# A change to a kernel

A Trainium2 kernel in raw Bass. Each change is traced through the code before it is run; then its result is given, and at the end why.

## The inputs

From the reference program:

~~~python
D_MODEL = 1024
BATCH = 1
SEQ = 512
DEPTH = 1
D_INNER = 2 * D_MODEL
D_ATTN = D_INNER // 2
D_SSM = D_INNER - D_ATTN
SB_HEAD_DIM = 64
SB_HEADS = D_ATTN // SB_HEAD_DIM
SSM_HEAD_DIM = 64
SSM_HEADS = D_SSM // SSM_HEAD_DIM
SSM_GROUPS = 2
SSM_STATE = 128
CONV_WIDTH = 4
SSD_CHUNK = 128
Q_BLOCK = 128
NORM_EPS = 1e-6
D_XBC = D_SSM + 2 * SSM_GROUPS * SSM_STATE
D_PROJ = 4 * D_ATTN + D_XBC + SSM_HEADS + D_SSM
DT_MIN = 1e-3
DT_MAX = 1e-1
DEPTH_2 = 2
ROPE_THETA = 500000.0
D_FF = 4 * D_MODEL
N_EVEN = (DEPTH_2 + 1) // 2
N_ODD = DEPTH_2 // 2
A_HEADS = 8
A_HEAD_DIM = 64
A_WIDTH = A_HEADS * A_HEAD_DIM
A_ROT_DIM = A_HEAD_DIM // 4
IDX_HEADS = 16
IDX_DIM = 64
TOPK_MAX = 256
B_GROUPS = 8
B_GROUP_DIM = 64
B_WIDTH = B_GROUPS * B_GROUP_DIM
CONV_WIDTH_2 = 3
EVEN_COLS = (A_WIDTH, A_WIDTH, A_WIDTH,
             IDX_HEADS * IDX_DIM, IDX_DIM, IDX_HEADS,
             B_WIDTH, B_WIDTH, B_WIDTH)
EVEN_IN_WIDTH = sum(EVEN_COLS)
EVEN_OUT_WIDTH = A_WIDTH + B_WIDTH
def setup_inputs(seed=0):
    out = dict(first_inputs(seed))
    for name, value in second_inputs(seed + 1).items():
        if name != "x":
            out[name + "_2"] = value
    return out
def setup_inputs(seed=0):
    import zlib
    import numpy as np
    out = dict(_drawn_inputs(seed))
    spreads = {}
    factors = {'conv_b': 4.149,
     'norm_mix_post_2': 3.173,
     'norm_ffn_pre_2': 3.345,
     'norm_ffn_post_2': 3.465,
     'odd_q_norm_2': 8.0,
     'odd_kv_norm_2': 4.819}
    for name, (base, spread) in spreads.items():
        noise = np.random.default_rng([zlib.crc32(name.encode()), seed]).standard_normal(out[name].shape)
        drawn = base * np.exp(spread * noise) if base else spread * noise
        out[name] = jnp.asarray(drawn.astype(out[name].dtype))
    for name, factor in factors.items():
        out[name] = (out[name] * factor).astype(out[name].dtype)
    return out
~~~

## The kernel

This version passes the check below. Parts that the changes do not touch are left out, as marked.

~~~python
import math
from contextlib import ExitStack
import concourse.bass as bass
from concourse import mybir
F32 = mybir.dt.float32
F32R = mybir.dt.float32r
I32 = mybir.dt.int32
ACT = mybir.ActivationFunctionType
ALU = mybir.AluOpType
AX = mybir.AxisListType.X
P = 128
SEQ = 512
DM = 1024
TT = SEQ // P
KT = DM // P
# ... lines 16 to 22 left out
H1 = 16
HD = 64
# ... lines 25 to 27 left out
A_H = 8
TOPK = 128
C_H = 16
C_QK = 96
# ... lines 32 to 78 left out
def raw_table(PH):
    count, table = [0] * 4, {}
    def load(key, slot):
        count[slot] += 1
        table[key] = (slot, 16 * count[slot])
# ... lines 84 to 108 left out
def build_program(nc, x, c, w_ada, b_ada, norm_in_gain, w_in, conv_w, conv_b, dt_bias, a_log, d_skip,
# ... lines 110 to 114 left out
    TR = transpose_table()
    RAW = raw_table(PH)
# ... lines 117 to 123 left out
    def S(name):
        if name not in sems:
            sems[name] = ctx.enter_context(nc.semaphore(name))
        return sems[name]
# ... lines 128 to 133 left out
    def at(name, shape, dtype=F32, offset=None):
# ... lines 135 to 173 left out
    row_a = at("row_a", [P, DM])
    row_b = at("row_b", [P, DM])
# ... lines 176 to 178 left out
        return at(name, shape, dtype, offset=A0 + int(kb * KB))
# ... lines 180 to 202 left out
    swapped = at("swapped", [P, 2, 2, SEQ], offset=place["row_a"])
    assert place["row_b"] == place["row_a"] + 4 * KB
# ... lines 205 to 224 left out
    ldm_lo = at("ldm_lo", [P, H1, P], F32R, offset=place["row_a"])
# ... lines 226 to 229 left out
    qk_tm = arena("qk_tm", [P, TT, DM], 16)
# ... lines 231 to 237 left out
    qkt = arena("qkt", [P, KT, SEQ], 78)
# ... lines 239 to 243 left out
    den_wide = [arena(f"den_wide{s}", [P, TT, 2 * HD], 28 + 2 * s) for s in range(2)]
# ... lines 245 to 253 left out
    hid_b = [at("hid_b0", [P, 2, SEQ], offset=place["row_b"]), at("hid_b1", [P, 2, SEQ], offset=place["junk"])]
# ... lines 255 to 263 left out
    q_tm = arena("q_tm", [P, TT, C_H * C_QK], 27)
    kt3 = arena("kt3", [C_QK, C_H, SEQ], 51)
    v3 = arena("v3", [P, TT, DM], 83)
    rtm = arena("rtm", [P, 4, TT * C_H * 16], 0)
    qth = [arena(f"qth{s}", [P, SEQ], 2 * s) for s in range(2)]
    pr3 = [arena("pr30", [P, 1280], 9), arena("pr31", [P, 1280], 16)]
    unused_half = place[f"whi{(PH['wo3'][0] + 1) % 2}"]
    prt3 = [arena("prt30", [P, 1280], 4), arena("prt31", [P, 1280], 21), at("prt32", [P, 1280], offset=unused_half),
            at("prt33", [P, 1280], offset=place["row_a"])]
    den_wide3 = [at("den_wide30", [P, TT, 2 * HD], offset=place["row_a"] + 5 * KB), arena("den_wide31", [P, TT, 2 * HD], 14)]
# ... lines 274 to 277 left out
    PDT = ctx.enter_context(nc.psum_tensor("PDT", [P, 4, SEQ], F32))
    PM = ctx.enter_context(nc.psum_tensor("PM", [P, 4, SEQ], F32))
    PD = [PDT[:, b, :] for b in range(4)]
    PX = [PM, PDT]
# ... lines 282 to 298 left out
    QB_AT = {3: (0, 0), 2: (1, 0), 0: (1, 384), 1: (2, 0)}
# ... lines 300 to 317 left out
    def parted(w, unit, k):
        return w[unit % 2][:, 1024 * k:1024 * k + 1024].rearrange("p (h c d) -> p c h d", c=2, d=HD)
    def halves(w, unit, k):
        return w[unit % 2][:, 1024 * k:1024 * k + 1024].rearrange("p (c h d) -> p c h d", c=2, d=HD)
# ... lines 322 to 339 left out
        after = PH[names[names.index(name) + 1]][1]
# ... lines 341 to 350 left out
    NARROW_BANK = {"dt": 0, "kiw": 1}
    OUT_FIRST = [(0, 0, b) for b in (3, 0, 1, 2)]
    FIRST_OUT = {name: [(name,) + p for p in OUT_FIRST] for name in ("wo2", "wo3")}
    GATE_PIECES = pieces("gates", 3)[16:]
    Z_FIRST = [("z_attn", 0, 0, b) for b in (1, 2, 3, 0)]
    SB_PIECES = pieces("xbc", 3) + pieces("z_ssm", 2) + [("dt", 0, 0, 0)] + Z_FIRST + pieces("z_attn", 1)[4:]
    SCAN_PIECES = pieces("wout_a", 2)
# ... lines 358 to 363 stand in the diff
        return {("z_attn", 0, 0): 0, ("wo2", 0, 0): 2, ("wo3", 0, 0): 2}.get((name, r, h), 3)
    def index_pieces(step):
        pair, t = step // 3, step % 3 + 1
        if t == 1 or (t == 2 and pair in (0, 4)):
            return []
# ... lines 369 to 385 left out
    def head_group(h):
        return TR["heads"][0] + 1 + h + max(0, (h - 4) // 2)
    def den_group(pair):
        if pair < A_H // 2:
            return TR["den2"][0] + pair
        pair -= A_H // 2
        return TR["heads"][0] + 1 + min(C_H, 2 * pair + 6) + pair
    def den_bank(pair):
        return PM[:, 0, :] if pair in (A_H // 2 - 1, (A_H + C_H) // 2 - 1) else PDT[:, 3, :]
# ... lines 395 to 399 left out
    def rotation(view, heads, half, c, s, tmp):
        n = TT * heads * half
        shape = [P, TT, heads, half]
        cb = c[:, :, :].unsqueeze(2).to_broadcast(shape)
        sb = s[:, :, :].unsqueeze(2).to_broadcast(shape)
        x1, x2 = view[:, :, :, 0:half], view[:, :, :, half:2 * half]
# ... lines 406 to 411 left out
    def _(sp):
        def load(dst, src, sem="params"):
            sp.dma_start(dst, src).then_inc(S(sem), 16)
        def unit(u, par, kn, n, src):
            if not isinstance(u, int) or u >= 2:
                sp.wait_ge(S("w_split"), u - 1)
            sp.dma_start(wview(wraw[par], kn, n), src).then_inc(S(f"w_loaded{par}"), 16)
        def columns(name, w, n_chunks, c0, k0=0):
            u0 = PH[name][0]
            def body(i):
                cc = c0 + i * 512 if isinstance(i, int) else sp.snap(i * 512 + c0)
# ... lines 423 to 426 left out
            loop(sp, n_chunks, body)
        def mlp(name, j, tiles):
            u0 = PH[name][0]
            def into(key, src):
                slot = RAW[key][0]
                sp.dma_start(wview(wraw[slot], 4, 512), src).then_inc(S(f"w_loaded{slot}"), 16)
            def up(c, h):
                into(u0 + CHUNKS[c] + h, w1_v[j][:, 4 * h:4 * h + 4, 512 * c:512 * c + 512])
            def down(key, c, h):
                into(key, w2_v[j][:, 4 * c:4 * c + 4, 512 * h:512 * h + 512])
            def split(offset):
                sp.wait_ge(S("w_split"), u0 + offset + 1)
# ... lines 439 to 442 left out
            sp.wait_ge(S("tr_done"), TR[tiles][0] + 8)
# ... lines 444 to 495 left out
        load(prm_c[0:8, :], c.rearrange("a (k p) -> (a k) p", p=P), "params_c")
        load(prm_c[8:32, :], b_ada[0].rearrange("(k p) -> k p", p=P), "params_c")
        load(prm_c[32:40, :], norm_in_gain[0].rearrange("(k p) -> k p", p=P), "params_c")
        def ada(n):
            cc = ADA_COLUMNS[n // 2]
            load(wview(ADA_SLOTS[n if n < 8 else n - 4], 4, 512), w_ada_v[:, 4 * (n % 2):4 * (n % 2) + 4, cc:cc + 512],
# ... lines 502 to 504 left out
        for t in range(TT):
            load(xres[:, t, :], x[0, t * P:(t + 1) * P, :], f"x_loaded{t}")
        for n in range(3):
            ada(n)
        for part, sem in enumerate(("ada_part", "ada_loaded3")):
            load(wview(ADA_SLOTS[3], 4, 512)[:, 2 * part:2 * part + 2, :],
                 w_ada_v[:, 4 + 2 * part:6 + 2 * part, ADA_COLUMNS[1]:ADA_COLUMNS[1] + 512], sem)
# ... lines 512 to 515 left out
        with nc.allow_non_contiguous_dma(reason="512 positions"):
            load(pos_i[:, :], positions_2[0].rearrange("(t p) -> p t", p=P))
        load(prm_a[C_CW:C_CW + 48, :], conv_w[0].rearrange("j (k p) -> (j k) p", p=P))
        load(prm_a[C_CB:C_CB + 12, :], conv_b[0].rearrange("(k p) -> k p", p=P))
        load(prm_a[C_SBG:C_SBG + 8, :], sb_norm_gain[0].rearrange("(k p) -> k p", p=P))
        load(prm_a[C_SSG:C_SSG + 8, :], ssm_norm_gain[0].rearrange("(k p) -> k p", p=P))
        load(prm_b[C_QN:C_QN + 3, :], odd_q_norm_2[0].rearrange("(k p) -> k p", p=P))
        load(prm_b[C_KN:C_KN + 2, :], odd_kv_norm_2[0].rearrange("(k p) -> k p", p=P))
        load(prm_b[C_CW2:C_CW2 + 12, :], even_conv_w_2[0].rearrange("j (k p) -> (j k) p", p=P))
        load(small[:, 0:16], dt_bias[0].partition_broadcast(P))
        load(small[:, 16:32], a_log[0].partition_broadcast(P))
        load(small[:, 32:48], d_skip[0].partition_broadcast(P))
        for h in range(2):
            unit(2 + h, h, 4, 512, w_in_v[:, 4 * h:4 * h + 4, 512:1024])
        sp.wait_ge(S("dve_pieces"), 3)
        ada(8)
        sp.wait_ge(S("dve_pieces"), 4)
        ada(9)
        sp.wait_ge(S("pe_pieces"), 3)
        ada(10)
        sp.wait_ge(S("dve_pieces"), 5)
        ada(11)
        load(row_b[:, :], b_ada[0][2 * DM:3 * DM].partition_broadcast(P), "row_b_loaded")
        columns("k", w_in_v, 2, DM)
        columns("v", w_in_v, 2, 2 * DM)
        def swap_halves(pair):
            if pair >= 2:
                sp.wait_ge(S("sb_z"), 3 * (2 * pair - 2))
            for half in range(2):
                src = qk_sb[HD * half:HD * half + HD, :, pair, :]
                load(swapped[HD - HD * half:2 * HD - HD * half, pair % 2, :, :], src, f"swapped{pair % 2}")
        for b in range(4):
            sp.wait_ge(S(f"bank_free{b}"), PH["v"][1][b])
        swap_halves(0)
        sp.wait_ge(S("gate_made"), 2)
# ... lines 551 to 567 left out
        for n in range(4):
            h = n % 2
            if n == 2:
                sp.wait_ge(S("y_gated"), TT)
                load(xres[:, :, :], x[0].rearrange("(t p) n -> p t n", p=P), "x_loaded0")
                load(row_a[:, :], norm_f_gain.partition_broadcast(P), "row_a_loaded")
            unit(u0 + n, (u0 + h) % 2, 4, 512,
                 w_out_v[:, 8 + 4 * h:12 + 4 * h, 512 * (n // 2):512 * (n // 2) + 512])
        load(row_c[:, :], norm_mix_pre_2[0].partition_broadcast(P), "row_pre")
        columns("qi", w_even_v, 1, 1536)
# ... lines 578 to 585 stand in the diff
        for i, cc in enumerate((2640 + 512, 2640 + 1024, 2640)):
# ... lines 587 to 596 stand in the diff
        load(row_c[:, :], norm_ffn_pre_2[0].partition_broadcast(P), "row_pre")
        mlp("mlp0", 0, "ffn0")
        sp.wait_ge(S("xn_turnable"), TURNABLE["ffn0"] + TT)
        sp.wait_ge(S("part_made"), parts_made(0, 3, P5))
        load(row_c[:, :], norm_mix_pre_2[1].partition_broadcast(P), "row_pre")
# ... lines 602 to 614 left out
        for n in range(4):
            h = n % 2
            if n == 1:
                sp.wait_ge(S("tr_read"), TR["heads"][0] + 1)
                for m, (first, end) in enumerate(K_SPREAD):
                    load(kt3[C_NOPE:C_QK, first:end, :],
                         kt3[C_NOPE:C_QK, 0:1, :].to_broadcast([C_QK - C_NOPE, end - first, SEQ]), f"k_rope_spread{m}")
            unit(u0 + n, (u0 + h) % 2, 4, 512, w_oo_v[:, 4 * h:4 * h + 4, 512 * (n // 2):512 * (n // 2) + 512])
        sp.wait_ge(S("att_out"), (A_H + C_H) // 2)
        load(row_b[:, :], norm_mix_post_2[1].partition_broadcast(P), "row_b_loaded")
        load(row_c[:, :], norm_ffn_pre_2[1].partition_broadcast(P), "row_pre")
        mlp("mlp1", 1, "ffn1")
        sp.wait_ge(S("x_made"), X_MADE["post_ffn0"] + TT)
        load(row_a[:, :], norm_ffn_post_2[1].partition_broadcast(P), "row_a_loaded")
        for t in range(TT):
            sp.wait_ge(S("x_made"), X_MADE["post_ffn1"] + t + 1)
            sp.dma_start(out[0, t * P:(t + 1) * P, :], xres[:, t, :]).then_inc(S("stored"), 16)
        sp.wait_ge(S("stored"), 16 * TT)
    @block.tensor
    def _(pe):
        mm = nc.tensor.matmul
# ... lines 636 to 640 left out
        def tm(bank, n, act, k0, ws, kn, nn, c0, start, stop, t, ready=None):
            hi, lo = act
            wh, wl = wview(whi[ws], kn, nn), wview(wlo[ws], kn, nn)
            for k in range(kn):
# ... lines 645 to 647 left out
                mm(bank, sth, wh[:, k, c0:c0 + n], start=start and k == 0, stop=False)
                mm(bank, sth, wl[:, k, c0:c0 + n], start=False, stop=False)
                last = mm(bank, stl, wh[:, k, c0:c0 + n], start=False, stop=stop and k == kn - 1)
# ... lines 651 to 662 left out
        def two_units(name, first, r, i, stride, feature_major, n=512, ready=None):
# ... lines 664 to 682 left out
        def transposes(name, nk, src, first=0):
            for k in range(first, nk):
                n = TR[name][0] + k
                pe.wait_ge(S("tr_read"), max(TR[name][0], n - 3))
                for t in range(TT):
                    last = nc.tensor.transpose(PM[:, k % 4, t * P:t * P + P], src(t, k), ident[:, :])
                last.then_inc(S("tr_done"), 1)
        def tile_transposes(name, first=0, end=TT):
            for n in range(2 * first, 2 * end):
                t, q = n // 2, n % 2
                pe.wait_ge(S("xn_turnable"), TURNABLE[name] + t + 1)
                pe.wait_ge(S("tr_read"), max(TR[name][0], TR[name][0] + n - 3))
# ... lines 695 to 698 left out
        def last_chunk(name, first, r, tiles, turned):
            u0 = PH[name][0] + first
            def half(b, h):
# ... lines 702 to 705 left out
            for b in range(3):
                half(b, 0)
            unit_wait(u0 + 1)
            full(half(0, 1), 0)
            full(half(1, 1), 1)
            half(3, 0).then_inc(S("w_used"), 1)
            full(half(2, 1), 2)
            tile_transposes(tiles, 0, turned)
            full(half(3, 1), 3)
        def tiles_and_units(tiles, name, n):
            u0 = PH[name][0]
            def high(b, h):
                wh = wview(whi[(u0 + h) % 2], 4, n)
                for k in range(4):
                    rows = slice(b * P, b * P + P)
# ... lines 721 to 730 left out
            for b in range(2):
                pe.wait_ge(S("tr_read"), TR[tiles][0] + 2 * (b + 1))
# ... lines 733 to 745 left out
            for h in range(2):
                for b in (2, 3):
                    if h == 0:
                        pe.wait_ge(S("tr_read"), TR[tiles][0] + 2 * (b + 1))
# ... lines 750 to 756 left out
        def transposed(name, nk):
            pe.wait_ge(S("tr_read"), TR[name][0] + nk)
        def mlp(name, layer, tiles, after):
# ... lines 760 to 772 left out
            def first_up():
                early, late = slice(0, 2 * P), slice(2 * P, 4 * P)
                pe.wait_ge(S("tr_read"), TR[tiles][0] + 4)
# ... lines 776 to 788 left out
                pe.wait_ge(S("tr_read"), TR[tiles][0] + 8)
# ... lines 790 to 799 left out
            def products(p):
                d, base = PAIRED[p], 33 * layer + 8 * p
                def product(n, side, start, ready):
# ... lines 803 to 813 left out
                    def high(t):
                        for k in range(4):
                            rows = slice(t * P, t * P + P)
                            mm(banks[t], part_hi[n][:, k, rows], wh[:, k, :], start=start and k == 0, stop=False,
                               skip_group_check=True)
                            mm(banks[t], part_lo[n][:, k, rows], wh[:, k, :], start=False, stop=False,
                               skip_group_check=True)
                    def low(t):
                        for k in range(4):
                            last = mm(banks[t], part_hi[n][:, k, t * P:t * P + P], wl[:, k, :], start=False, stop=k == 3,
                                      skip_group_check=True)
# ... lines 825 to 877 left out
        def weigh(n, bank, more=0):
# ... lines 879 to 890 left out
        def fold(chunk, made):
            pe.wait_ge(S("dve_pieces"), made)
            for j in range(4):
                c0 = 4 * (chunk % 2) + j
# ... lines 895 to 940 left out
        def sb_scores(h):
            own, pair = slice(HD * (h % 2), HD * (h % 2) + HD), h // 2
            other = slice(HD - own.start, 2 * HD - own.start)
            def product(n, c0, s, rows, q, k, first):
                w = SEQ - s * P
                mm(PM[:, n, c0:c0 + w], k[rows, s * P:s * P + P], q[rows, s * P:SEQ], start=first, stop=False,
                   skip_group_check=True)
            q_own, k_own = qt[:, pair, :], kt[:, pair, :]
            q_other, k_other = swapped[:, pair % 2, 0, :], swapped[:, pair % 2, 1, :]
            if h % 2 == 0:
                pe.wait_ge(S(f"swapped{pair % 2}"), 32 * (pair // 2 + 1))
# ... lines 952 to 966 left out
        def sb_tails(h):
            def tail(n, c0, w, ones_or_triangle, columns, last):
                o = PM[:, n, c0:c0 + w]
                for part in (sb_hi, sb_lo):
# ... lines 971 to 975 left out
                    op = mm(o, ones_or_triangle[:, :], moving, start=False, stop=last and part is sb_lo,
                            skip_group_check=True)
                return op
            for n, blocks in enumerate(SB_CHUNKS):
# ... lines 980 to 985 left out
                s, c0 = blocks[0]
                last = tail(n, c0 + P, SEQ - s * P - P, neg_one, SB_LATER[s], True)
                last.then_inc(S("sb_tail"), 1)
        def sb_values(pair):
# ... lines 990 to 994 left out
            for s in range(TT):
                cj, cc = SB_AT[s]
                a, w = SB_FIRST[cj] + cc, SEQ - s * P
                for e in range(2):
                    h = 2 * pair + e
                    last = mm(PM[HD * e:HD * e + HD, 3, s * P:SEQ], vo[:, s, h * HD:h * HD + HD],
                              weights_at(h)[:, a:a + w], start=s == 0, stop=s == TT - 1, skip_group_check=True)
# ... lines 1002 to 1004 left out
        pe.wait_ge(S("tr_read"), 2)
        pe.wait_ge(S("gate_made"), 2)
# ... lines 1007 to 1017 left out
        def turn_narrow(name, n, bank):
            own = NARROW_BANK[name]
            pe.wait_ge(S(f"bank_free{own}"), PH[name][1][own] + 1)
# ... lines 1021 to 1067 left out
        pe.wait_ge(S("tr_read"), TR["scan"][0] + 8)
# ... lines 1069 to 1084 left out
        def segment(n):
# ... lines 1086 to 1089 left out
            for b in range(2):
                h = g * HG + 4 * b
                for part in (ldm_hi, ldm_lo):
                    last = mm(PM[:, b, :], tri_gt[:, :], part[:, h:h + 4, :].rearrange("p h l -> p (h l)"),
                              start=part is ldm_hi, stop=part is ldm_lo)
            last.then_inc(S("scan_seg"), 1)
        segment(0)
        for n in range(2 * TT):
# ... lines 1098 to 1111 left out
            for h in range(HG):
                a = (g * HG + h) * HD
                last = mm(PM[:, 2, h * HD:h * HD + HD], dec[g][:, h, :], xdt[:, a:a + HD], start=True, stop=True)
# ... lines 1115 to 1134 left out
        two_units("wout_s", 0, 0, 0, 2, False, ready=lambda h, b: pe.wait_ge(S("tr_read"), TR["y_ssm"][0] + 4 * h + 4))
# ... lines 1136 to 1142 left out
        for half in range(2):
            pe.wait_ge(S("qi_roped"), half + 1)
            transposes("qi", 4 * half + 4, lambda t, k: qi_tm[:, t, k * P:k * P + P], 4 * half)
# ... lines 1146 to 1148 left out
        for pair in range(H1 // 2):
            for t in range(1, TT):
# ... lines 1151 to 1153 left out
                for e in range(2):
                    rows = slice(HD * e, HD * e + HD)
# ... lines 1156 to 1167 left out
            mm(PD[b], wh[:, k, b * P:b * P + P], hhi[:, 4 + k, :], start=False, stop=False)
            mm(PD[b], wh[:, k, b * P:b * P + P], hlo[:, 4 + k, :], start=False, stop=False)
            last = mm(PD[b], wl[:, k, b * P:b * P + P], hhi[:, 4 + k, :], start=False, stop=k == 3)
            if k == 3:
                full(last, b)
# ... lines 1173 to 1179 stand in the diff
            X = PX[n % 2]
# ... lines 1181 to 1187 stand in the diff
            pe.wait_ge(S("probs_s"), n)
            pe.wait_ge(S("probs_v"), n)
        def turn_probs(n, p):
            X = PX[n % 2]
            pe.wait_ge(S("att_exps"), 4 * n + 4)
            for t in (3, 2, 0, 1):
                for j in range(t + 1):
                    at_column = KEY_FIRST[j] + (t - j) * P
                    b, c0 = at_column // SEQ, at_column % SEQ
                    a = QB_FIRST[t] + j * P
                    last = nc.tensor.transpose(X[:, b, c0:c0 + P], p[n % 2][:, a:a + P], ident[:, :])
            last.then_inc(S("att_turned"), 1)
        def turn_den(pair, wide):
            pe.wait_ge(S("den_wide"), 2 * pair + 2)
            pe.wait_ge(S("tr_read"), den_group(pair))
# ... lines 1203 to 1205 left out
        def pair_values(pair, first, keys, pt, v):
# ... lines 1207 to 1210 left out
            for s in keys:
                a, w = KEY_FIRST[s], SEQ - s * P
                for half in range(2):
                    c0 = (2 * (pair - first) + half) * HD
                    last = mm(PM[HD * half:HD * half + HD, 3, s * P:SEQ], v[:, s, c0:c0 + HD],
                              pt[(2 * pair + half) % 4][:, a:a + w], start=s == 1, stop=s == 0, skip_group_check=True)
            if keys[-1] == 0:
                last.then_inc(S("att_pv"), 1)
        wo2 = FIRST_OUT["wo2"] + pieces("wo2", 1)[4:]
        for h in range(A_H + 3):
            if h < A_H:
                if h >= 2:
                    probs_taken(h - 1)
# ... lines 1224 to 1231 stand in the diff
                turn_probs(h - 1, pr)
            if h in (1, 2):
                gate_part(h + 1)
            if h == 3:
                pe.wait_ge(S("bank_free3"), PH["wo2"][1][3])
            if h == A_H + 1:
                pe.wait_ge(S("conv2_done"), 4)
                pe.wait_ge(S("tr_read"), den_group(A_H // 2 - 1))
# ... lines 1240 to 1247 left out
        pe.wait_ge(S("attn_low"), KT + A_H // 2)
# ... lines 1249 to 1268 left out
        def turn_k_rope():
            pe.wait_ge(S("mla_roped"), 1)
            for t in range(TT):
                last = nc.tensor.transpose(PM[0:C_QK - C_NOPE, 2, t * P:t * P + P], kva[:, t, 256:288], ident[:, :])
            last.then_inc(S("tr_done"), 1)
        def turn_q(h):
            if h == 0:
                pe.wait_ge(S("mla_roped"), 2)
            elif h >= 2:
                pe.wait_ge(S("tr_read"), head_group(h))
            X = PDT if h else PM
            for t in range(TT):
                last = nc.tensor.transpose(X[0:C_QK, 3, t * P:t * P + P], q_tm[:, t, h * C_QK:h * C_QK + C_QK], ident[:, :])
# ... lines 1282 to 1308 left out
        turn_q(1)
        for h in range(C_H + 3):
            n = A_H + h
            if h < C_H:
                probs_taken(n - 1)
                pe.wait_ge(S("tr_read"), head_group(h) + 1)
# ... lines 1315 to 1321 stand in the diff
                turn_probs(n - 1, pr3)
            if h in (1, 2):
                if h == 2:
                    pe.wait_ge(S("bank_free2"), taken[2])
                full(value_product((u0 + 1) % 2, h + 1, PM[:, 3, :]), h + 1)
            if h == 3:
                pe.wait_ge(S("bank_free3"), taken[3])
            if h == C_H + 1:
                pe.wait_ge(S("tr_read"), den_group((A_H + C_H) // 2 - 1))
                pe.wait_ge(S("attn_low"), KT + A_H // 2 + 4)
                piece(*FIRST_OUT["wo3"][0])
            if h >= 3 and h % 2:
                pair_values((n - 3) // 2, A_H // 2, (1, 3), prt3, v3)
                turn_den((n - 3) // 2, den_wide3)
            elif h >= 4:
                pair_values((n - 4) // 2, A_H // 2, (2, 0), prt3, v3)
        for p in FIRST_OUT["wo3"][1:]:
            piece(*p)
        pe.wait_ge(S("attn_low"), KT + (A_H + C_H) // 2)
# ... lines 1341 to 1345 left out
    def _(act):
# ... lines 1347 to 1374 left out
        def split_tiles(name, nk, gain, k0, after, first=0, units_left=0):
            act.wait_ge(S("w_used"), PH[after][0] - units_left)
            for k in range(first, nk):
                act.wait_ge(S("tr_done"), TR[name][0] + k + 1)
                nc.scalar.activation(hhi[:, k0 + k, :], PM[:, k % 4, :], ACT.Copy, scale=gain(k))\
                    .then_inc(S("tr_hi"), 1)
        def copy_tiles(name, nk, dst, scale=lambda k: 1.0, func=ACT.Copy, first=0):
            for k in range(first, nk):
                act.wait_ge(S("tr_done"), TR[name][0] + k + 1)
                nc.scalar.activation(dst(k), PM[:, k % 4, :], func, scale=scale(k))\
                    .then_inc(S("tr_read"), 1)
# ... lines 1386 to 1411 left out
        def norm_tiles(order, s, result, x_ready, name, after, unit, first_half=True):
            for step, t in order:
# ... lines 1414 to 1423 left out
                else:
                    if t == 0:
                        act.wait_ge(S("w_used"), after)
                    for q in range(2):
                        n = 2 * t + q
                        act.wait_ge(S("tr_done"), TR[name][0] + n + 1)
# ... lines 1430 to 1444 left out
        def mlp(name, layer):
# ... lines 1446 to 1465 left out
            def plain_parts(p, g):
                tiles = slice(2 * g, 2 * g + 2)
# ... lines 1468 to 1479 left out
            def late_high(n, source=None, summed=None):
# ... lines 1481 to 1483 left out
                for g in range(2):
                    if summed is not None:
                        act.wait_ge(S("part_summed"), 32 * layer + 24 + 2 * summed + g + 1)
                    tiles = slice(2 * g, 2 * g + 2)
# ... lines 1488 to 1567 left out
        def modulated(half):
            act.wait_ge(S("mod_made"), half + 1)
            act.wait_ge(S(f"xt_read{half}"), TT)
# ... lines 1571 to 1577 left out
        for r in range(2):
            for u in ((2,), (3, 4))[r]:
                hi(0, u, 0)
            for b in range(4):
                full_wait(act, "q", b, r, 2 * r + 1)
                nc.scalar.activation(qt[:, 4 * r + b, :], PD[b], ACT.Copy, scale=HD ** -0.5)\
# ... lines 1584 to 1597 left out
        def sb_head(h):
            for n in range(3):
                a = slice(SB_LN[n], SB_LN[n] + SB_WIDE[n])
# ... lines 1601 to 1606 left out
            for n in range(3):
                a = slice(*SB_SPLIT[n])
# ... lines 1609 to 1614 left out
            for n in range(3):
                a = slice(SB_FIRST[n], SB_FIRST[n] + SB_WIDE[n])
# ... lines 1617 to 1619 left out
        def after_piece(name, r, h, b):
# ... lines 1621 to 1624 left out
            if h == 1 and name != "z_attn":
# ... lines 1626 to 1630 left out
                else:
                    dst = {"z_ssm": zs, "wout_a": mix, "qk2": qk_tm}[name][:, b, 512 * r:512 * r + 512]
# ... lines 1633 to 1648 left out
        def turned_scan(first, end):
            copy_tiles("scan", min(end, 8), lambda k: yt[:, :, k * P:k * P + P], func=ACT.Silu, first=first)
            copy_tiles("scan", end, lambda k: b_tm[:, :, (k - 8) * P:(k - 7) * P], first=max(first, 8))
# ... lines 1652 to 1739 left out
        copy_tiles("qi", 8, lambda k: qit[:, k, :])
        copy_tiles("ki", 1, lambda k: kit[:, :])
        hi(0, PH["qk2"][0] + 1, 0)
        for pair in range(H1 // 2):
# ... lines 1744 to 1751 left out
                for p in index_pieces(step):
                    after_piece(*p)
        rounds("v2", 1, lambda i, b: v2[:, b, :])
        act.wait_ge(S("idx_sum"), 3 * H1)
        rounds("gates", 2, lambda i, b: [gc[:, b, 2:SEQ + 2], xi[:, b, :]][i], unrolled=True)
# ... lines 1757 to 1763 stand in the diff
            nc.scalar.activation(hhi[:, 4 + f, :], ca[:, f, :], ACT.Copy).then_inc(S("conv2_hi"), 1)
        def exps(n, p, m, d, order):
            s = n % 2
            if n >= 2:
                act.wait_ge(S("att_turned"), n - 1)
            if n >= 4:
                act.wait_ge(S("den_wide"), n - 3)
            for q, t in order:
                b, c0 = QB_AT[t]
                w = (t + 1) * P
                act.wait_ge(S("att_max"), 4 * n + (1, 3, 3, 4)[q])
                nc.scalar.activation(p[s][:, QB_FIRST[t]:QB_FIRST[t] + w], PX[s][:, b, c0:c0 + w], ACT.Exp, scale=-1.0,
# ... lines 1776 to 1781 left out
        def turned_den(pair):
# ... lines 1783 to 1785 left out
            nc.scalar.activation(lat[pair % 2][:, :], den_bank(pair), ACT.Copy).then_inc(S("tr_read"), 1)
# ... lines 1787 to 1789 left out
        for h in range(A_H + 4):
            if h < A_H:
                exps(h, pr, mx, den, ((0, 3), (1, 2)))
            if 1 <= h <= A_H:
                turned(h - 1, prt)
            if h < A_H:
# ... lines 1796 to 1802 left out
            if h >= 3 and h % 2 and h < A_H + 3:
# ... lines 1804 to 1836 left out
        def turned_q(h):
            act.wait_ge(S("tr_done"), head_group(h) + 1)
            X = PDT if h else PM
            nc.scalar.activation(qth[h % 2][0:C_QK, :], X[0:C_QK, 3, :], ACT.Copy, scale=-C_QK ** -0.5)\
                .then_inc(S("tr_read"), 1)
        u0 = PH["ukv"][0]
        hi(0, u0 + 1, 0)
        for n in range(2):
            for b in range(4):
# ... lines 1846 to 1850 left out
                nc.scalar.activation(kt3[0:C_NOPE, h0, :], PD[b][0:HD, :], ACT.Copy)
                nc.scalar.activation(kt3[0:C_NOPE, h0 + 1, :], PD[b][HD:P, :], ACT.Copy).then_inc(S(f"bank_free{b}"), 1)
# ... lines 1853 to 1857 left out
            if n == 0:
                act.wait_ge(S("tr_done"), TR["heads"][0] + 1)
                nc.scalar.activation(kt3[C_NOPE:C_QK, 0, :], PM[0:C_QK - C_NOPE, 2, :], ACT.Copy)\
                    .then_inc(S("tr_read"), 1)
        turned_q(1)
        hi(0, u0 + 2, 0)
        for h in range(C_H + 4):
            n = A_H + h
# ... lines 1866 to 1886 left out
        sums = mlp_sums("mlp1")
# ... lines 1888 to 1892 left out
    def _(pool):
        g = nc.gpsimd
        def lo(i, base, stride):
# ... lines 1896 to 1899 left out
            if isinstance(i, int) and base in KEYS_VALUES:
                for k in range(2):
                    part = g.tensor_tensor(halves(wlo, base, k), parted(wraw, base, k), fl(halves(whi, base, k)), ALU.subtract)
                part.then_inc(S("w_split"), 1)
                return
            step = n // 4 if isinstance(i, int) and base in IN_QUARTERS else n
            for c0 in range(0, n, step):
                cols = slice(c0, c0 + step)
                part = g.tensor_tensor(wlo[base % 2][:, cols], wraw[base % 2][:, cols], fl(whi[base % 2][:, cols]),
                                       ALU.subtract)
            part.then_inc(S("w_split"), 1)
# ... lines 1911 to 1947 left out
        pool.wait_ge(S("gate_made"), 2)
# ... lines 1949 to 1982 left out
        def widen(n, d, wide):
            pair, c0 = n // 2, HD * (n % 2)
# ... lines 1985 to 2038 left out
    def _(dve):
# ... lines 2040 to 2045 left out
        def split_tiles(name, nk, gain, k0):
            for k in range(nk):
                dve.wait_ge(S("tr_hi"), TR[name][1] + k + 1)
                v.scalar_tensor_tensor(out=hlo[:, k0 + k, :], in0=PM[:, k % 4, :], scalar=gain(k),
                                       in1=fl(hhi[:, k0 + k, :]), op0=ALU.mult, op1=ALU.subtract)\
                    .then_inc(S("tr_read"), 1)
        def norm_tiles(order, s, name, row_wait, **steps):
            if name is not None:
                dve.wait_ge(S("row_pre"), row_wait)
            for step, t in order:
# ... lines 2056 to 2061 left out
                elif step == "C":
                    for q in range(2):
                        n = 2 * t + q
                        dve.wait_ge(S("tr_hi"), TR[name][1] + n + 1)
                        tile_lo = (slice(None), slice(4 * q, 4 * q + 4), slice(t * P, t * P + P))
                        v.tensor_tensor(hlo[tile_lo], PM[:, n % 4, :].rearrange("p (k c) -> p k c", k=4),
                                        fl(hhi[tile_lo]), ALU.subtract).then_inc(S("tr_read"), 1)
                else:
                    steps[step](t)
        def rope(view, heads, half, c, s, tmp, sem=None):
# ... lines 2072 to 2084 left out
        def weigh(n, fresh, row=None, k0=0):
# ... lines 2086 to 2103 left out
        def modulation(half):
            cols = slice(4 * half, 4 * half + 4)
            dve.wait_ge(S("mod_sum"), 2 * half + 2)
# ... lines 2107 to 2113 left out
            dve.wait_ge(S("mod_made"), half + 1)
            dve.wait_ge(S(f"xt_read{half}"), TT)
# ... lines 2116 to 2143 left out
        v.tensor_copy(col_a[:, 0:ROWS_A], PM[:, 2, 0:ROWS_A]).then_inc(S("tr_read"), 1)
        v.tensor_copy(col_b[:, 0:ROWS_B], PM[:, 2, P:P + ROWS_B]).then_inc(S("tr_read"), 1)
        dve.wait_ge(S("row_b_loaded"), 16)
        dve.wait_ge(S("params"), 16 * N_PARAMS)
        for i in range(2):
            dve.wait_ge(S("gate_sum"), i + 1)
            v.tensor_tensor(gate[:, 512 * i:512 * i + 512], PM[:, i, :], row_b[:, 512 * i:512 * i + 512], ALU.add)\
                .then_inc(S("gate_made"), 1)
# ... lines 2152 to 2157 left out
        for part in TWO_PI:
# ... lines 2159 to 2179 left out
        def narrow_out(name, n):
            own = NARROW_BANK[name]
            dve.wait_ge(S("w_used"), PH[name][0] + 1)
            v.tensor_copy(tall[0:n, :], PD[own][0:n, :]).then_inc(S(f"bank_free{own}"), 1)
# ... lines 2184 to 2279 left out
        def per_head(row, t, g, n=HG):
# ... lines 2281 to 2290 left out
        dve.wait_ge(S("tr_done"), TR["scan"][0] + 4)
# ... lines 2292 to 2294 left out
        dve.wait_ge(S("tr_read"), TR["scan"][0] + 8)
# ... lines 2296 to 2310 left out
        for t in range(TT):
# ... lines 2312 to 2320 left out
            for g in range(GROUPS):
                n = 2 * t + g
                cols = slice(g * 512, g * 512 + 512)
# ... lines 2324 to 2337 left out
                link(v.tensor_tensor(heads(xd[:, :]), heads(yt[:, t, cols]),
                                     small[:, 32 + g * HG:32 + g * HG + HG].unsqueeze(2).to_broadcast([P, HG, HD]),
# ... lines 2340 to 2356 left out
        first, second = slice(0, 512), slice(512, DM)
# ... lines 2358 to 2378 left out
        def last_norm(t):
            dve.wait_ge(rms_made(3), rms_count(3, t))
            v.scalar_tensor_tensor(out=xres[:, t, :], in0=xres[:, t, :], scalar=rstd[:, 3, t:t + 1], in1=row_a[:, :],
                                   op0=ALU.mult, op1=ALU.mult).then_inc(S("x_made"), 1)
        dve.wait_ge(S("row_a_loaded"), 16)
# ... lines 2384 to 2406 left out
        rope(qi_tm[:, :, 0:512].rearrange("p t (h d) -> p t h d", d=HD), H1 // 2, 8, cosq, sinq, rt, S("qi_roped"))
# ... lines 2408 to 2411 left out
        link(v.tensor_scalar(kiw[:, :, 128:144], turned_kiw[:, :, 64:80], H1 ** -0.5 * HD ** -0.5, None, ALU.mult))
        rope(kiw[:, :, 0:64].rearrange("p t (h d) -> p t h d", d=HD), 1, 8, cosq, sinq, rt)
        v.tensor_copy(kiw[:, :, 64:128], kiw[:, :, 0:64]).then_inc(S("ki_roped"), 1)
        phase_done(dve, "qi2")
        rope(qi_tm[:, :, 512:DM].rearrange("p t (h d) -> p t h d", d=HD), H1 // 2, 8, cosq, sinq, rt, S("qi_roped"))
# ... lines 2417 to 2450 left out
        rope(qk_tm[:, :, :].rearrange("p t (h d) -> p t h d", d=HD), H1, 8, cosq, sinq, rt, S("qk_roped"))
# ... lines 2452 to 2455 left out
            col = [col_b[:, C_CW2 + 4 * j + f:C_CW2 + 4 * j + f + 1] for j in range(3)]
            link(v.tensor_scalar(ca[:, f, :], gc[:, f, 0:SEQ], col[0], None, ALU.mult))
            for j in (1, 2):
                link(v.scalar_tensor_tensor(out=ca[:, f, :], in0=gc[:, f, j:j + SEQ], scalar=col[j], in1=ca[:, f, :],
                                            op0=ALU.mult, op1=ALU.add))
        def row_least(n, m, far):
            for q, t in enumerate((3, 2, 0, 1)):
                b, c0 = QB_AT[t]
                dve.wait_ge(S("att_logits"), 3 * n + [1, 2, 2, 3][q])
                z = PX[n % 2][:, b, c0:c0 + (t + 1) * P]
                v.tensor_tensor_reduce(z, z, far(t), 1.0, ABOVE_ALL, ALU.add, ALU.min, m[:, n % 4, t:t + 1])\
                    .then_inc(S("att_max"), 1)
        def turned(n, pt):
            dve.wait_ge(S("att_turned"), n + 1)
            if n >= 4:
                dve.wait_ge(S("att_pv"), n // 2 - 1)
            v.tensor_copy(pt[n % 4][:, SEQ:1280], PX[n % 2][:, 1:3, :].rearrange("p a b -> p (a b)")[:, 0:1280 - SEQ])\
# ... lines 2473 to 2476 left out
        def over_den(pair):
            dve.wait_ge(S("att_pv"), pair + 1)
            dve.wait_ge(S("tr_read"), den_group(pair) + 1)
# ... lines 2480 to 2485 left out
        for h in range(A_H + 4):
# ... lines 2487 to 2489 left out
            if h < A_H:
                row_least(h, mx, lambda t: bias_q[:, t, 0:(t + 1) * P] if t else causal[:, 3 * P:SEQ])
            if 1 <= h <= A_H:
# ... lines 2493 to 2496 left out
        dve.wait_ge(S("row_b_loaded"), 32)
        first = times_row("wo2", 5, mix2, row_b, 0)
        for t in range(TT):
            first(t)
        norm_tiles(FFN_ORDER, 5, "ffn0", 32, M=times_row("wo2", 5, mix2, row_b, 1),
                   X=onto_x(5, mix2, banks_freed("wo2")))
        def mlp(name, layer):
# ... lines 2504 to 2509 left out
            def parts(p, g):
                tiles = slice(2 * g, 2 * g + 2)
# ... lines 2512 to 2606 left out
            def last_products():
# ... lines 2608 to 2614 left out
                slot, other = RAW[u0 + o, "b"][0], RAW[u0 + o + turn_of(3, P3)][0]
                for key in ((u0 + o, "b"), u0 + o + turn_of(3, P3)):
                    dve.wait_ge(S(f"w_loaded{RAW[key][0]}"), RAW[key][1])
                v.tensor_tensor(wraw[slot][:, :], wraw[slot][:, :], wraw[other][:, :], ALU.add).then_inc(S("w_summed"), 1)
# ... lines 2619 to 2682 left out
        dve.wait_ge(S("row_a_loaded"), 32)
        norm_tiles(MIX1_ORDER, 7, "mix1", 48, **ends("mlp0"), M=row_times("mlp0", row_a),
                   X=onto_x(7, mixr, rows_applied(0)))
# ... lines 2686 to 2709 left out
        dve.wait_ge(S("row_b_loaded"), 48)
        first = times_row("wo3", 11, mix3, row_b, 0)
        for t in range(TT):
            first(t)
        norm_tiles(FFN_ORDER, 11, "ffn1", 64, M=times_row("wo3", 11, mix3, row_b, 1),
                   X=onto_x(11, mix3, banks_freed("wo3")))
        mlp("mlp1", 1)
        dve.wait_ge(S("row_a_loaded"), 48)
        norm_tiles(LAST_ORDER, 13, None, 0, **ends("mlp1"), M=row_times("mlp1", row_a),
                   X=onto_x(13, mixr, rows_applied(1)))
# ... lines 2720 to 2739 left out
~~~

## The check

Each version is built for the chip and then run in the instruction-level simulator with its race detector on. The run must end, and the outputs must be finite and agree with the reference within bounds. A version can fail by a data race, a semaphore race, a deadlock, NaN or inf, wrong values, a read of memory that it has not written, or a refusal by the build. The simulator fills memory that was never written with NaN and refuses most reads of bytes that still belong to an earlier tile. The race detector takes semaphore waits and drains, with what follows from them, as order. Queue order serves between TensorE's matmuls and transposes, except in the row-tile case below; on another engine it does not order a compute instruction's write after an earlier compute instruction's read, whatever the distance. It also counts as data races, when nothing orders them, two engines on one PSUM bank and 32-partition quadrant, reads included; two matmuls from different row tiles of one tiling mode into one bank and quadrant; and two Pool instructions in which different Q7 cores both read or both write the same 16 partitions, the cores being counted from each operand's start partition. A wait on an engine's compute instruction covers its earlier compute instructions. Most reads of SBUF or PSUM bytes last written under another tensor's name are refused, padding included.

## Change 1, to the kernel above

~~~diff
--- before.py
+++ after.py
@@ -358,6 +358,7 @@
     def k_tile(name, h):
         return 4 * (1 - h if name == "wo2" else h)
     INDEX_PIECES = pieces("qk2", 2)
+    QK_TILES = [0, 4, 1, 5, 2, 6, 3, 7]
     dt_head = SB_PIECES.index(("dt", 0, 0, 0)) // 3
     assert SB_PIECES.index(("dt", 0, 0, 0)) % 3 < 2
     def last_bank(name, r, h):
@@ -578,8 +579,6 @@
         u0 = PH["kiw"][0]
         unit(u0, u0 % 2, 8, 80, w_even_v[:, :, 2560:2640])
         columns("qi2", w_even_v, 1, 2048)
-        sp.wait_ge(S("gate_made"), 2)
-        load(row_b[:, :], norm_mix_post_2[0].partition_broadcast(P), "row_b_loaded")
         columns("qk2", w_even_v, 2, 0)
         columns("v2", w_even_v, 1, DM)
         u0 = PH["gates"][0]
@@ -587,10 +586,25 @@
             for h in range(2):
                 unit(u0 + 2 * i + h, (u0 + h) % 2, 4, 512, w_even_v[:, 4 * h:4 * h + 4, cc:cc + 512])
         sp.wait_ge(S("x_made"), X_MADE["first_out"] + TT)
-        load(row_a[:, :], norm_ffn_post_2[0].partition_broadcast(P), "row_a_loaded")
+        def swap_softmax(pair):
+            sp.wait_ge(S("tr_read"), TR["qk"][0] + 2 * pair + 2)
+            if pair >= 2:
+                sp.wait_ge(S("att_logits"), 6 * (pair - 1))
+            for half in range(2):
+                load(swapped[HD - HD * half:2 * HD - HD * half, pair % 2, :, :],
+                     qkt[HD * half:HD * half + HD, pair:pair + 5:4, :], f"swapped{pair % 2}")
         u0 = PH["wo2"][0]
         for i in range(2):
+            if i:
+                swap_softmax(2)
+                swap_softmax(3)
+                sp.wait_ge(S("att_logits"), 3 * A_H)
+                load(row_b[:, :], norm_mix_post_2[0].partition_broadcast(P), "row_b_loaded")
+                load(row_a[:, :], norm_ffn_post_2[0].partition_broadcast(P), "row_a_loaded")
             for h in range(2):
+                if (i, h) == (0, 1):
+                    swap_softmax(0)
+                    swap_softmax(1)
                 k = k_tile("wo2", h)
                 unit(u0 + 2 * i + h, (u0 + h) % 2, 4, 512, w_eo_v[:, k:k + 4, 512 * i:512 * i + 512])
         sp.wait_ge(S("conv2_done"), 4)
@@ -1173,7 +1187,7 @@
         for k, p in enumerate(GATE_PIECES[:7]):
             piece(*p)
             pe.wait_ge(S("qk_roped"), 1)
-            transposes("qk", k + 1 + k // 6, lambda t, k: qk_tm[:, t, k * P:k * P + P], k)
+            transposes("qk", k + 1 + k // 6, lambda t, k: qk_tm[:, t, QK_TILES[k] * P:QK_TILES[k] * P + P], k)
         gate_part(0)
         transposed("qk", 8)
         def logits(n, q, k):
@@ -1181,7 +1195,7 @@
             for t in (3, 2, 0, 1):
                 b, c0 = QB_AT[t]
                 w = (t + 1) * P
-                last = mm(X[:, b, c0:c0 + w], q(t), k(w), start=t != 0, stop=t != 2, skip_group_check=True)
+                last = mm(X[:, b, c0:c0 + w], q(t), k(t, w), start=t != 0, stop=t != 2, skip_group_check=True)
                 if t != 2:
                     last.then_inc(S("att_logits"), 1)
         def probs_taken(n):
@@ -1224,8 +1238,17 @@
                 if h == 1:
                     for b in range(3):
                         pe.wait_ge(S(f"bank_free{b}"), PH["wo2"][1][b])
-                p0, f = HD * (h % 2), h // 2
-                logits(h, lambda t: qkt[p0:p0 + HD, f, t * P:t * P + P], lambda w: qkt[p0:p0 + HD, 4 + f, 0:w])
+                f = h // 2
+                own, other = [slice(HD * (e % 2), HD * (e % 2) + HD) for e in (h, h + 1)]
+                if h % 2 == 0:
+                    pe.wait_ge(S(f"swapped{f % 2}"), 32 * (H1 // 4 + f // 2 + 1))
+                def query(t):
+                    part = swapped[other, f % 2, 0, :] if t in (0, 2) else qkt[own, f, :]
+                    return part[:, t * P:t * P + P]
+                def key(t, w):
+                    part = swapped[other, f % 2, 1, :] if t in (0, 2) else qkt[own, 4 + f, :]
+                    return part[:, 0:w]
+                logits(h, query, key)
             if h == 1:
                 gate_part(1)
             if 1 <= h <= A_H:
@@ -1315,7 +1338,7 @@
                 for m, (first, end) in enumerate(K_SPREAD):
                     if h == first:
                         pe.wait_ge(S(f"k_rope_spread{m}"), 16)
-                logits(n, lambda t: qth[h % 2][0:C_QK, t * P:t * P + P], lambda w: kt3[:, h, 0:w])
+                logits(n, lambda t: qth[h % 2][0:C_QK, t * P:t * P + P], lambda t, w: kt3[:, h, 0:w])
             if h + 2 < C_H:
                 turn_q(h + 2)
             if 1 <= h <= C_H:
@@ -1757,7 +1780,8 @@
         hi(0, PH["gates"][0] + 5, 0)
         for k, p in enumerate(GATE_PIECES[:7]):
             after_piece(*p)
-            copy_tiles("qk", k + 1 + k // 6, lambda k: qkt[:, k, :], lambda k: -HD ** -0.5 if k < 4 else 1.0, first=k)
+            copy_tiles("qk", k + 1 + k // 6, lambda k: qkt[:, QK_TILES[k], :],
+                       lambda k: -HD ** -0.5 if QK_TILES[k] < 4 else 1.0, first=k)
         def convolution2_high(f):
             act.wait_ge(S("w_used"), PH["wo2"][0])
             act.wait_ge(S("conv2_out"), f + 1)
~~~

### Trace

1. The diff in order.
 - Line 361: adds `QK_TILES = [0, 4, 1, 5, 2, 6, 3, 7]`.
 - SP near 578: drops the `gate_made` wait and the `row_b` load.
 - SP near 587: moves the `row_a` load and adds `swap_softmax`, which reads `qkt`, writes `swapped` (the bytes of `row_a` and `row_b`) and raises `swapped0/1`. It waits on `tr_read` and `att_logits`. Both row loads now come before the second pair of wo2 units.
 - PE near 1173: transposes take tiles in `QK_TILES` order.
 - `logits`: `k(w)` becomes `k(t, w)`.
 - PE head loop: t 0 and 2 read `swapped[other]`, with a wait on `swapped{f%2}`.
 - PE near 1315: the second caller gets `lambda t, w`.
 - ACT: `qkt` is stored at `QK_TILES[k]`, with the scale chosen by tile.

2. Tile order. Position k=0 transposes tile 0 into PM bank 0 and ACT stores `qkt[:,0,:]` scaled by -HD**-0.5. Position 1 is tile 4, scale 1.0. Position 5 is tile 6. At k=6 the end is 6+1+1=8, so positions 6 and 7 give tiles 3 and 7. Banks go by position (`k % 4`) on both engines. All eight tiles are written once, with q scaled and k plain. The order agrees on both sides.

3. Does `swap_softmax` read finished tiles? `TR["qk"][0] + 2 * pair + 2` gives +2, +4, +6, +8. After +2, tiles 0 and 4 are stored; after +8, tiles 3 and 7. The slice `pair:pair+5:4` names pair and pair+4; for pair 3 it is 3:8:4, which is 3 and 7, inside KT=8. Source and destination are both [64, 2, 512], with partitions in dim 0 and a contiguous last dim. Closed by the `tr_read` wait.

4. Which half lands where? half 0 copies partitions 0:64 to 64:128 and half 1 the reverse. Head 0 has own=0:64 and other=64:128, so `swapped[64:128, 0, 0, :]` is head 0's query and index 1 its key. Head 1 has own=64:128 and other=0:64, and the copy of its rows 64:128 is there. Head 7 has f=3, slot 1, other=0:64. Query and key of each product start on the same partitions. Values are equal to the old ones.

5. Counts on `swapped0/1`. The stick-breaking part has H1//2=8 pairs, four per slot, 32 each: 128. The new waits are 32*(4 + f//2 + 1): f=0 and 1 want 160, f=2 and 3 want 192. Each new swap adds 2*16=32 to its slot. swap 0 makes `swapped0` 160 and swap 2 makes it 192. Could swap 2's partial increments satisfy the wait for 160? It is issued only after `att_logits >= 6`, which heads 0 and 1 supply after PE has passed the 160 wait. Swap 3 waits for 12, heads 2 and 3 included, after the slot 1 wait. No wait can be met by the wrong DMA.

6. Reuse of `swapped`. Slot 0 is read by heads 0 and 1 at t=2 and t=0. Order is (3, 2, 0, 1), with increments at 3, 0 and 1, so 6 is reached at head 1's t=1, after its t=0 and t=2. The Trainium skill's TensorE page states that matmuls start and complete in program order, so the count covers the unincremented t=2 as well. Slot 1 before swap 3 needs 12, reached by head 3. The row loads wait for 3*8=24, every softmax head. Closed.

7. Earlier owners of these bytes. One slot is 2*512*4 = 4 KiB, so slot 0 is `row_a` and slot 1 is `row_b`. `row_a` held norm_f_gain, read by `last_norm`; the kept wait `X_MADE["first_out"] + TT` covers all four reads. `row_b` held b_ada, long consumed, and `ldm_lo` was over both; SP waited `y_gated >= TT` before loading `row_a`, and `x_made` is later still. Is the dropped `gate_made` wait needed? SP already waits `gate_made >= 2` before the scan, so it protected nothing further. Under the old program both rows held live gains from about this point, so no other tensor could live there in this window.

8. Row readers. DVE waits `row_b_loaded` 32 before `times_row("wo2", ...)` and `row_a_loaded` 32 before mix1. The numbers of loads stay the same, each load fills [P, DM] under its own name, and both are issued before the last wo2 units. No printed reader uses the gains sooner.

9. Name check on `swapped`. Each swap rewrites all 128 partitions and both 2 KiB parts of its slot, so PE never reads bytes left under `row_a` or `ldm_lo`. Closed.

10. PSUM row tiles. `QB_AT`: t=3 bank 0, t=2 bank 1 columns 0-383, t=0 bank 1 columns 384-511, t=1 bank 2. The pair sharing bank 1 is (2, 0), and both read `other`, one row tile. Own rows go to banks 0 and 2. Does a later head hit a bank from the other tile? X is `PX[n % 2]`, and head n+2 has the same parity, so each bank keeps its row tile; exps and turns are awaited by `probs_taken` between. t=2 has start=True and clears bank 1's bits, then t=0 with start=False overwrites its disjoint columns. Sound.

11. DVE's `row_least` waits +1 for bank 0, +2 for t=2 and t=0, +3 for bank 2. The +2 increment is t=0's, after t=2. Increments alternate row tiles, but completion is in program order as in step 6, so +1 means t=3.

12. Deadlock. SP loads wo2 unit u0, then waits for `tr_read` +2 and +4. Those transposes follow gate pieces, whose weights SP loaded before. Then u0+1 is issued. Swap 2 needs heads 0 and 1, which need swap 0, already issued, and the gate work. Swap 3 needs heads 2 and 3, fed by swap 1. Heads 4 to 7 need swaps 2 and 3; then 24 is reachable. Units u0+2 and u0+3 come after 24. Could a head need them? Slot u0%2 holds unit u0, first used by `FIRST_OUT["wo2"]`, which begins at h=A_H+1=9, after all logits. So u0+2 cannot be split before that. Some ACT and Pool lines in this loop are left out, but no printed line asks for u0+2 earlier.

13. Later writes over `qkt` (78 to 94 KiB) by `kt3` and `v3`. The swap DMAs' reads end before PE passes `swapped`, hence before `att_logits` 24, so any writer ordered after the softmax logits is ordered after them too.

14. Callers. `logits` has two callers and both take `(t, w)`. `query` and `key` are used at once, so their closures hold the current f, own and other.

15. Forecast: the riskiest new access is swap 2 overwriting slot 0 while head 1 may be reading it; `att_logits >= 6` closes it. Residual doubt sits in the left-out ACT and Pool lines and in how the detector treats increments that alternate row tiles. The version is expected to pass.

Verdict before the run: it passes the check (chance of passing: 83 in 100).

### Result

The version passed the check. It also gave the right result on a Trainium2 chip.

## Why change 1 passed

A near version failed with a data race:

~~~text
PsumBankConflict: PSUM bank conflict (core 0): PE WRITE(PM) and the earlier PE WRITE(PM) both use PSUM bank 5, partitions 0-31, and nothing orders them: the earlier instruction is PE instruction #3258 and engine PE is only synchronized with PE instructions through #3253. PSUM collision: two Tensor Engine matmuls from different row tiles (stationary operands at SBUF partitions 64 and 0, tiling mode 64x128) write the same PSUM bank quadrant (partitions 0-127 and 0-127) without ordering. The PE array runs different row tiles of one tiling mode concurrently; on trn2 this is NRT error 1004 (PSUM_COLLISION) at 4 or more fp32 columns per matmul and silently wrong sums at 1-2 columns.
[cut]
~~~

From that version to this one:

~~~diff
--- before.py
+++ after.py
@@ -1191,7 +1191,7 @@
         gate_part(0)
         transposed("qk", 8)
-        def logits(n, order, q, k):
+        def logits(n, q, k):
             X = PX[n % 2]
-            for t in order:
+            for t in (3, 2, 0, 1):
                 b, c0 = QB_AT[t]
                 w = (t + 1) * P
@@ -1244,10 +1244,10 @@
                     pe.wait_ge(S(f"swapped{f % 2}"), 32 * (H1 // 4 + f // 2 + 1))
                 def query(t):
-                    part = swapped[other, f % 2, 0, :] if t in (1, 2) else qkt[own, f, :]
+                    part = swapped[other, f % 2, 0, :] if t in (0, 2) else qkt[own, f, :]
                     return part[:, t * P:t * P + P]
                 def key(t, w):
-                    part = swapped[other, f % 2, 1, :] if t in (1, 2) else qkt[own, 4 + f, :]
+                    part = swapped[other, f % 2, 1, :] if t in (0, 2) else qkt[own, 4 + f, :]
                     return part[:, 0:w]
-                logits(h, (3, 2, 1, 0), query, key)
+                logits(h, query, key)
             if h == 1:
                 gate_part(1)
@@ -1339,5 +1339,5 @@
                     if h == first:
                         pe.wait_ge(S(f"k_rope_spread{m}"), 16)
-                logits(n, (3, 2, 0, 1), lambda t: qth[h % 2][0:C_QK, t * P:t * P + P], lambda t, w: kt3[:, h, 0:w])
+                logits(n, lambda t: qth[h % 2][0:C_QK, t * P:t * P + P], lambda t, w: kt3[:, h, 0:w])
             if h + 2 < C_H:
                 turn_q(h + 2)
@@ -2486,5 +2486,5 @@
             for q, t in enumerate((3, 2, 0, 1)):
                 b, c0 = QB_AT[t]
-                dve.wait_ge(S("att_logits"), 3 * n + ([1, 3, 3, 3] if n < A_H else [1, 2, 2, 3])[q])
+                dve.wait_ge(S("att_logits"), 3 * n + [1, 2, 2, 3][q])
                 z = PX[n % 2][:, b, c0:c0 + (t + 1) * P]
                 v.tensor_tensor_reduce(z, z, far(t), 1.0, ABOVE_ALL, ALU.add, ALU.min, m[:, n % 4, t:t + 1])\
~~~

The easiest thing to break was PSUM bank 1 of each head's logits. `QB_AT` gives t=2 `(1, 0)` and t=0 `(1, 384)`, so both products write that bank, on all 128 partitions, with no wait between them. `part = swapped[other, f % 2, 0, :] if t in (0, 2) else qkt[own, f, :]` and its `key` twin keep them on the same 64 partitions, so they share one row tile and queue order is enough. The own rows serve t=3 and t=1, alone in banks 0 and 2.

The near version chose `t in (1, 2)`. There t=2 came from `other` and t=0 from `own`. For an even head `own` starts at partition 0 and `other` at 64, and `PX[n % 2]` is PM. The message reports just this: two PE writes to PM, one bank (5, likely PM's bank 1), stationary operands at partitions 64 and 0. That it is the t=2 and t=0 pair is likely, as the message names no t.

The deciding rule is in the message and in the Trainium skill's PSUM page, which agree: different row tiles of one tiling mode may not write one bank and quadrant without order. The swap buffers hold too: `sp.wait_ge(S("att_logits"), 6 * (pair - 1))` holds each rewrite until the slot's earlier heads are read.

The trace in hindsight. The forecast was right. Step 10 decided it: it placed t=2 and t=0 in bank 1, both on `other`, and the own-row products in banks 0 and 2. The recounts hold: waits of 160 and 192, rewrites after 6 and 12, row loads after 24. Step 12 rested partly on left-out lines for the first use of the wo2 units, and step 13 made its order for later writers of `qkt` conditional. The pass settles both for the simulator, and also the doubt about increments that alternate row tiles; the right result on the chip agrees.

To carry over. When matmuls are split between two row tiles by moving some operands to other partitions, list the PSUM bank of every product and check that products of one tiling mode sharing a bank and quadrant start on the same operand partitions or have a wait or an explicit drain between them.
